# Three sequence mixers and a product-key expert layer for 512 tokens

A Trainium2 kernel in Tile, and a series of changes to it. Each change is traced through the code, then its result is given.

The kernel runs three sequence mixers (`nsa`, `dil`, `mixer2`) over a resident tile `x`, then a product-key expert layer over 512 tokens. Most projection weights and activations are split into high and low float32r parts, which `mm3` multiplies in three TensorE passes accumulating in PSUM; ScalarE and VectorE evacuate PSUM and share the elementwise work with GpSimd. In the expert layer `route` picks 16 experts per head: token tile 0 gathers its expert rows by indirect DMA, while `gates` turns the picks of tokens 128 to 511 into dense gate tables through one-hot matmuls. A last loop over expert pairs scales the expert activations by these gates and accumulates into six PSUM tiles. Pools with tagged slots and automatically derived dependencies order everything, and `issue_after` queues the gathers' VectorE work behind chosen instructions.

## The inputs

The reference program's inputs, by name, type and shape:

~~~text
x: float32 [1, 512, 1024]
c: float32 [1, 1024]
norm_g: float32 [2, 1024]
ada_w: float32 [2, 1024, 3072]
ada_b: float32 [2, 3072]
nsa_w_in: float32 [1, 1024, 2864]
nsa_pe_k: float32 [1, 32, 64]
nsa_pe_v: float32 [1, 32, 64]
nsa_ck_w1: float32 [1, 2048, 256]
nsa_ck_w2: float32 [1, 256, 64]
nsa_cv_w1: float32 [1, 2048, 256]
nsa_cv_w2: float32 [1, 256, 64]
nsa_w_out: float32 [1, 1024, 1024]
dil_w_in: float32 [1, 1024, 4096]
dil_w_out: float32 [1, 1024, 1024]
final_g: float32 [1024]
c_2: float32 [1, 1024]
positions_2: int32 [1, 512]
ada_w_2: float32 [1, 1024, 6144]
ada_b_2: float32 [1, 6144]
norm1_g_2: float32 [1, 1024]
w_in_2: float32 [1, 1024, 2304]
q_norm_g_2: float32 [1, 64]
k_norm_g_2: float32 [1, 64]
sinks_2: float32 [1, 8]
conv_w_2: float32 [1, 3, 512]
attn_out_g_2: float32 [1, 512]
conv_out_g_2: float32 [1, 512]
w_out_2: float32 [1, 1024, 1024]
norm2_g_2: float32 [1, 1024]
peer_wq_2: float32 [1, 1024, 2048]
peer_subkeys_2: float32 [1, 8, 2, 128, 128]
peer_u_2: float32 [1, 16384, 1024]
peer_v_2: float32 [1, 16384, 1024]
~~~

## The kernel

This version passes the check below. Parts that the changes do not touch are left out, as marked.

~~~python
from contextlib import ExitStack
import numpy as np
import concourse.bass as bass
import concourse.tile as tile
from concourse import mybir
F32 = mybir.dt.float32
F32R = mybir.dt.float32r
BF16 = mybir.dt.bfloat16
F16 = mybir.dt.float16
I32 = mybir.dt.int32
U32 = mybir.dt.uint32
U16 = mybir.dt.uint16
AF = mybir.ActivationFunctionType
ALU = mybir.AluOpType
AX = mybir.AxisListType
PSUM = bass.MemoryType.PSUM
P = 128
T = 512
NT = T // P
D = 1024
KD = D // P
CW = 256
NE = 128
NEG = -1e30
def pack(w, widths):
    out, c = [], 0
    for n in widths:
        out.append(w[:, c:c + n].reshape(KD, P, n).transpose(1, 0, 2).reshape(-1))
        c += n
    assert c == w.shape[1]
    return np.concatenate(out)
def cols(v):
    return v.reshape(-1, P).T
NSA_W = [CW] * 3 + [48] + [CW] * 8
DIL_W = [CW] * 16
B2_W = [CW] * 9
def constants():
# ... lines 38 to 51 left out
    c["mcmp"] = cm.reshape(NT, P, 32).transpose(1, 0, 2).astype(b16)
    inv = (10000.0 ** (-np.arange(32, dtype=np.float32) / np.float32(32))).astype(np.float32)
    ang = (np.arange(T, dtype=np.float32)[:, None] * inv[None, :]).astype(np.float32).astype(np.float64)
    co, si = np.cos(ang).astype(np.float32).T, np.sin(ang).astype(np.float32).T
    c["rope"] = np.stack([np.tile(co, (4, 1)), np.tile(si, (4, 1))], 1)
    pm = np.zeros((P, P), np.float32)
# ... lines 58 to 69 left out
    c["io16"] = np.broadcast_to(np.arange(P)[:, None], (P, P, 8)).astype(np.float16)
    c["io50"] = np.broadcast_to(np.arange(50), (P, 50)).astype(np.uint16)
    c["invf"] = np.broadcast_to(10000.0 ** (-np.arange(0, 64, 2, dtype=np.float32) / np.float32(64)), (P, 32)).astype(np.float32)
    return c
def prep(x, c, norm_g, ada_w, ada_b, nsa_w_in, nsa_pe_k, nsa_pe_v, nsa_ck_w1, nsa_ck_w2, nsa_cv_w1,
# ... lines 75 to 118 left out
def body(tc, i, o):
    nc = tc.nc
    V, A, G, TE, S = nc.vector, nc.scalar, nc.gpsimd, nc.tensor, nc.sync
    ctx = ExitStack()
    def pool(name, bufs, st=None, **k):
        if "space" not in k:
            k["reuse_waits"] = "tile"
        return (st or ctx).enter_context(tc.tile_pool(name=name, bufs=bufs, **k))
# ... lines 127 to 137 left out
    def load_const(name, shape, dt=F32, pl=None, src=None):
        t = (pl or cp).tile(shape, dt, name="c_" + name)
        S.dma_start(t, i[name] if src is None else src)
        return t
    xst = ExitStack()
    x = pool("xp", 1, xst, side="right").tile([P, NT, D], F32, name="x")
    c1 = load_const("c1", [P, KD])
    for t in range(NT):
        S.dma_start(x[:, t, :], i["x"][t * P:(t + 1) * P, :])
    adab = [load_const(f"ab{l}", [P, 24]) for l in range(2)]
    ng = [load_const(f"ng{l}", [P, KD]) for l in range(2)]
    last = {}
    def behind(*names):
        st = ExitStack()
        for n in names:
            if n in last:
                st.enter_context(tc.issue_after(last[n].ins))
        return st
    ident = load_const("ident", [P, P])
    ones = cp.tile([P, P], F32, name="ones")
    V.memset(ones, 1.0)
    A.activation(c1, c1, AF.Silu)
    def rsqrt_(dst, v, n):
        h = sm.tile([P, n], I32, name="rs_h", tag="rs_h")
        V.tensor_scalar(h, v.bitcast(I32), 1, None, op0=ALU.logical_shift_right)
        y = sm.tile([P, n], F32, name="rs_y", tag="rs_y")
        V.tensor_scalar(y.bitcast(I32), h, -1.0, float(0x5F3759DF), op0=ALU.mult, op1=ALU.add)
        for it in range(3):
            a_ = sm.tile([P, n], F32, name="rs_a", tag="rs_a")
            V.scalar_tensor_tensor(a_, y, -0.5, v, op0=ALU.mult, op1=ALU.mult)
            b_ = sm.tile([P, n], F32, name="rs_b", tag="rs_b")
            V.tensor_mul(b_, a_, y)
            y2 = dst if it == 2 else sm.tile([P, n], F32, name="rs_y", tag="rs_y")
            V.scalar_tensor_tensor(y2, b_, 1.5, y, op0=ALU.add, op1=ALU.mult)
            y = y2
    def chunks(src, widths):
        r, off = [], 0
        for n in widths:
            r.append((src[off:off + P * KD * n].rearrange("(p k n) -> p k n", p=P, k=KD), n))
            off += P * KD * n
        return r
    def load_raw(view, n):
        r = wraw.tile([P, KD, CW], F32, name="wr", tag="wr")
        if n == 0:
            r = r.rearrange("p (e k) n -> p e (k n)", e=2)
            S.dma_start(r, view)
            return r
        S.dma_start(r[:, :, :n], view)
        return r
    def load_split(view, n, lo_eng=None, wait=True, r=None):
        r = load_raw(view, n) if r is None else r
        hi = wsp.tile([P, KD, CW], F32R, name="whi", tag="whi")
        lo = wsp.tile([P, KD, CW], F32R, name="wlo", tag="wlo")
        with behind(*("stats", "scaled", "hi") if wait else ()):
            A.activation(hi[:, :, :n], r[:, :, :n], AF.Copy)
            (lo_eng or V).tensor_tensor(lo[:, :, :n], r[:, :, :n], hi[:, :, :n].bitcast(F32), op=ALU.subtract)
        return hi, lo
    def mm3(ps, sh, sl, mh, ml, first, last):
        TE.matmul(ps, sh, mh, start=first, stop=False)
        TE.matmul(ps, sh, ml, start=False, stop=False)
        TE.matmul(ps, sl, mh, start=False, stop=last)
    def gemm_T(hT, w, nblk, evac):
        hh, hl = hT
        for b in range(nblk):
            ps = psm.tile([P, T], F32, name="mmps", tag="mm")
            sl = slice(b * P, (b + 1) * P)
            for k in range(KD):
                mm3(ps, w[0][:, k, sl], w[1][:, k, sl], hh[:, k, :], hl[:, k, :], k == 0, k == KD - 1)
            evac(b, ps)
    def bank(t):
        return psm.tile([P, T], F32, name="mmps", tag="mm") if t < 2 else pss.tile([P, T], F32, name="sp", tag="sp")
    def gemm_N(hT, w, n, evac, order=None, wide=False):
        hh, hl = hT
        for t in range(NT):
            ps = bank(t if wide else 0)
            sl = slice(t * P, (t + 1) * P) if order is None else order(t)
            for k in range(KD):
                mm3(ps[:, :n], hh[:, k, sl], hl[:, k, sl], w[0][:, k, :n], w[1][:, k, :n], k == 0, k == KD - 1)
            evac(t, ps[:, :n])
    def ada_steps(*mods):
        ada_run(mods, [load_raw(m.views[m.n][0], CW) for m in mods])
    def ada_run(mods, rs):
        accs = [sm.tile([P, CW], F32, name="adacc", tag="adacc") for _ in mods]
# ... lines 221 to 230 left out
    class Cols:
        def __init__(self, views, ccol, bias, name):
            self.views, self.ccol, self.bias, self.n = views, ccol, bias, 0
            self.out = cp.tile([P, KD], F32, name=name)
        def put(self, acc):
            ps = pst.tile([P, T], F32, name="tps", tag="tps")
            for b in range(2):
                TE.matmul(ps[:, b:b + 1], acc[:, b * P:(b + 1) * P], ones[:, 0:1], start=True, stop=True)
            sl = slice(2 * self.n, 2 * self.n + 2)
            V.tensor_add(self.out[:, sl], ps[:, 0:2], self.bias[:, sl])
        def step(self, w):
            ps = psm.tile([P, T], F32, name="mmps", tag="mm")
            for k in range(KD):
                TE.matmul(ps[0:1, :CW], self.ccol[:, k:k + 1], w[:, k, :], start=k == 0, stop=k == KD - 1)
            row = sm.tile([P, CW], F32, name="adacc", tag="adacc")[0:1]
            A.activation(row, ps[0:1, :CW], AF.Copy)
            pt = pst.tile([P, T], F32, name="tps", tag="tps")
# ... lines 248 to 252 left out
    class Rows:
        def __init__(self, views, ccol, bias_row):
            self.views, self.ccol, self.n = views, ccol, 0
            self.out = gp.tile([P, D], F32, name="gate", tag="gate")
            with behind("loads"):
                S.dma_start(self.out, bias_row.to_broadcast([P, D]))
        def put(self, acc):
            ps = pst.tile([P, T], F32, name="tps", tag="tps")
            TE.matmul(ps[:, :CW], ones, acc, start=True, stop=True)
            sl = slice(self.n * CW, (self.n + 1) * CW)
            V.tensor_add(self.out[:, sl], self.out[:, sl], ps[:, :CW])
    ssq = [cp.tile([P, NT, 4], F32, name=f"ssq{j}") for j in range(2)]
    def square_sum(t, c, j=0):
        scr = sm.tile([P, CW], F32, name="sqs", tag="sqs", bufs=2)
        return A.activation(scr, x[:, t, c * CW:(c + 1) * CW], AF.Square, accum_out=ssq[j][:, t, c:c + 1])
    def rstd_x(fin, t0, t1):
        nt = t1 - t0
        ts = slice(t0, t1)
        pre = sm.tile([P, 2, NT], F32, name="np", tag="np")[:, :, :nt]
        V.reduce_sum(pre[:, 0], ssq[0][:, ts, 0:3], axis=AX.X)
        V.tensor_scalar(pre[:, 0], pre[:, 0], 1.0 / D, 1e-6, op0=ALU.mult, op1=ALU.add)
        v = sm.tile([P, 2 * NT], F32, name="nv", tag="nv")
# ... lines 275 to 282 left out
        r = sm.tile([P, 2 * NT], F32, name="nr", tag="nr")
        rsqrt_(r[:, :n], v[:, :n], n)
        return r[:, n - nt:n], r[:, :nt]
    def new_hT():
        return (hp.tile([P, KD, T], F32R, name="hTh", tag="hTh"), hp.tile([P, KD, T], F32R, name="hTl", tag="hTl"))
    def split(hi, lo, f):
        A.activation(hi, f, AF.Copy)
        return V.tensor_sub(lo, f, hi.bitcast(F32))
    def adaln(sh, sc, g, nat=None, fin=False, w0=None):
        with tc.tile_pool(name="nrm", bufs=1, reuse_waits="tile") as npool:
            y = npool.tile([P, NT, D], F32, name="y")
            late = sh.n < 4
            if late:
                rs, first_w = [], None
                for n in range(4):
                    if n == 3:
                        first_w = load_split(*w0, lo_eng=G, wait=False)
                    for m in (sc, sh):
                        if n == 2:
                            rs.append(load_raw(m.views[n][0], CW))
                        else:
                            rs.append(npool.tile([P, KD, CW], F32, name="wr", tag="wr", bufs=5))
# ... lines 305 to 317 left out
            if late:
                yT = npool.tile([P, KD, T], F32, name="yT")
                for k in range(KD):
                    ps = pst.tile([P, T], F32, name="tps", tag="tps")
# ... lines 322 to 324 left out
            a_ = sm.tile([P, KD], F32, name="amod", tag="amod", bufs=1)
            hT = new_hT()
            for n in range(4):
# ... lines 328 to 332 left out
                for k in (2 * n, 2 * n + 1):
                    if late:
                        src = yT[:, k, :]
                    else:
                        src = (pst.tile([P, T], F32, name="tps", tag="tps") if k % 5 < 2 else pss.tile([P, T], F32, name="sp", tag="sp"))
                        for t in range(NT):
                            TE.transpose(src[:, t * P:(t + 1) * P], y[:, t, k * P:(k + 1) * P], ident)
                    f = npool.tile([P, T], F32, name="hf", tag="hf", bufs=2)
                    if k % 2:
                        A.activation(f, src, AF.Identity, scale=a_[:, k:k + 1], bias=sh.out[:, k:k + 1])
                    else:
                        V.tensor_scalar(f, src, a_[:, k:k + 1], sh.out[:, k:k + 1], op0=ALU.mult, op1=ALU.add)
# ... lines 345 to 347 left out
                    if nat is not None:
                        ps = pst.tile([P, T], F32, name="tps", tag="tps")
# ... lines 350 to 352 left out
    def rope_T(src, dst, scl, wk, tab, rotr=None):
        ps = pst.tile([P, T], F32, name="tps", tag="tps")
        if rotr is None:
            TE.matmul(ps, rot, src, start=True, stop=True)
        else:
            sh = wk.tile([P, T], F32R, name="rsh", tag="rt2")
            sl = wk.tile([P, T], F32R, name="rsl", tag="rt1")
            split(sh, sl, src)
            TE.matmul(ps, rotr, sh, start=True, stop=False)
            TE.matmul(ps, rotr, sl, start=False, stop=True)
        t1 = wk.tile([P, T], F32, name="rt1", tag="rt1")
        t2 = wk.tile([P, T], F32, name="rt2", tag="rt2")
        G.tensor_tensor(t1, src, tab[:, 0, :], op=ALU.mult)
        V.tensor_mul(t2, ps, tab[:, 1, :])
        if dst is None:
            V.tensor_add(t1, t1, t2)
            return t1
        if scl == 1.0:
            V.tensor_add(dst, t1, t2)
        else:
            V.tensor_add(t1, t1, t2)
            A.activation(dst, t1, AF.Copy, scale=scl)
    def add_x(t, c, v, eng):
        csl = slice(c * CW, (c + 1) * CW)
        eng.tensor_tensor(x[:, t, csl], x[:, t, csl], v, op=ALU.add)
        q = square_sum(t, c)
        if c == 3:
            last["stats"] = q
    def proj_out(oT, wname, gate):
        for c, v_ in enumerate(chunks(i[wname], [CW] * 4)):
            w = load_split(*v_)
            csl = slice(c * CW, (c + 1) * CW)
            def ev(t, ps):
                tmp = sm.tile([P, CW], F32, name="po", tag="adacc")
                V.tensor_mul(tmp, ps, gate[:, csl])
                eng = V if c == 3 and t >= 2 else G
                add_x(t, c, tmp, eng)
            gemm_N(oT, w, CW, ev, wide=True)
    HS = [slice(0, 64), slice(64, P)]
    flip = [0]
    def evac(dst, src):
        flip[0] += 1
        if flip[0] % 4:
            A.activation(dst, src, AF.Copy)
        else:
            V.tensor_copy(dst, src)
    def banded(t0):
        return [(max(t - 1, 0) * P, min(t + 1, 2) * P, slice(t * P, (t + 1) * P)) for t in (t0, t0 + 1)]
    def probs(units, at, nm, den, r, extra=None, weight=None):
        bank = pss.tile([P, T], F32, name="sp", tag="sp")
# ... lines 403 to 425 left out
        pt = at.tile([P, T], F32, name="pt", tag="pt", bufs=4 if weight is None else 3)
# ... lines 427 to 429 left out
        if extra is not None:
            es = sm.tile([P, 2], F32, name="es", tag="es")[:, :len(units)]
# ... lines 432 to 437 left out
        tp = pst.tile([P, T], F32, name="tps", tag="tps")
# ... lines 439 to 442 left out
        pT = at.tile([P, T], F32, name="pT", tag="pT", bufs=3 if extra is None else 2)
        evac(pT[:, :off[-1]], tp[:, :off[-1]])
        return lambda j, kb: pT[:, off[j] + kb * P:off[j] + (kb + 1) * P]
    def transpose_blocks(pt, n, at, use_act, wid=T):
        tp = pst.tile([P, T], F32, name="tps", tag="tps")
        for kb in range(n // P):
            TE.transpose(tp[:, kb * P:(kb + 1) * P], pt[:, kb * P:(kb + 1) * P], ident)
        pT = at.tile([P, wid], F32, name="pT", tag="pT", bufs=3)
        if use_act:
            A.activation(pT[:, :n], tp[:, :n], AF.Copy)
        else:
            V.tensor_copy(pT[:, :n], tp[:, :n])
        return pT
# ... lines 456 to 459 left out
    for t in range(NT):
        scr = wsp.tile([P, KD, CW], F32R, name="whi", tag="wlo" if t < 2 else "whi").bitcast(F32).rearrange("p a b -> p (a b)")[:, :D]
# ... lines 462 to 483 left out
    def nsa():
# ... lines 485 to 489 left out
        kk = ap.tile([P, 2, 2, 2, T], F32R, name="kk")
        vn = ap.tile([P, NT, 256], F32, name="vn")
        kbd = ap.tile([P, 2, 64], F32, name="kbd")
        vbd = ap.tile([P, 2, 256], F32, name="vbd")
        zg = ap.tile([P, NT, 48], F32, name="zg")
        gw4 = ap.tile([P, 4], F32, name="gw4")
# ... lines 496 to 501 left out
        kc = cpool.tile([P, 2, 2, T], F32, name="kc")
        def evc(b, ps):
            tmp = wk.tile([P, T], F32, name="kctmp", tag="rt1")
            A.activation(tmp, ps, AF.Copy)
            A.activation(kc[0:64, b, 0, :], tmp[0:64, :], AF.Copy)
            S.dma_start(kc[0:64, b, 1, :], tmp[64:128, :])
            S.dma_start(kc[64:128, b, 0, 0:T - 1], tmp[0:64, 1:T])
            A.activation(kc[64:128, b, 1, 0:T - 1], tmp[64:128, 1:T], AF.Copy)
# ... lines 510 to 512 left out
        def evk(b, ps):
            tmp = cpool.tile([P, T], F32, name="kctmp", tag="rt3", bufs=2)
            A.activation(tmp, ps, AF.Copy)
            kr = rope_T(tmp, None, 1.0, wk, tab)
            for g in range(2):
                A.activation(kk[HS[g], g, b, 0, :], kr[HS[g]], AF.Copy)
                V.tensor_sub(kk[HS[g], g, b, 1, :], kr[HS[g]], kk[HS[g], g, b, 0, :].bitcast(F32))
                A.activation(kk[HS[1 - g], g, b], kk[HS[g], g, b].bitcast(F32), AF.Copy)
# ... lines 521 to 524 left out
        for b, nm in enumerate("kv"):
            w2 = load_const("w2" + nm, [P, 2, 64], F32, cpool)
            pe = load_const("pe" + nm, [P, 16], F32, cpool)
            blk = cpool.tile([P, 16, 2, 31], F32, name="blk", tag="blk")
# ... lines 529 to 532 left out
            hid = cpool.tile([P, 2, 2, 32], F32, name="hid", tag="hid")
            V.memset(hid, 0.0)
            hps = [pst.tile([P, T], F32, name="tps", tag="tps") for _ in range(2)]
            for l in range(16):
                if l % 4 == 0:
                    w1 = cpool.tile([P, 4, 256], F32, name="w1", tag="w1", bufs=2)
# ... lines 539 to 544 left out
            ps = pst.tile([P, T], F32, name="tps", tag="tps")
            if nm == "k":
                w2d = cpool.tile([P, 2, 2, 64], F32, name="w2d")
# ... lines 548 to 554 left out
            else:
                hr = cpool.tile([P, 2, 2, 4, 32], F32, name="hr")
# ... lines 557 to 570 left out
        zps = psm.tile([P, T], F32, name="mmps", tag="mm")
        for k in range(KD):
            mm3(zps[:48], w[0][:, k, :48], w[1][:, k, :48], hT[0][:, k, :], hT[1][:, k, :], k == 0, k == KD - 1)
        zs = cpool.tile([48, T], F32, name="zs")
        A.activation(zs, zps[:48], AF.Sigmoid)
        tp = pst.tile([P, T], F32, name="tps", tag="tps")
# ... lines 577 to 582 left out
        oTf = op.tile([P, KD, T], F32, name="oTf")
        gv = lambda t, br: zg[:, t, :].rearrange("p (h b) -> p h b", b=3)[:, :, br]
        for c in range(4):
            half = c // 2
            hs = slice(4 * c, 4 * c + 4)
            qT = at.tile([P, 2, T], F32, name="qT", tag="qT", bufs=1)
            qs = []
            w = load_split(*ch[4 + 2 * c], lo_eng=G)
            def ev(b, ps):
                A.activation(qT[:, b, :], ps, AF.Copy)
                qr = rope_T(qT[:, b, :], None, 0.125, wk, tab)
                q_ = at.tile([P, 2, T], F32R, name="qs", tag="qs", bufs=3)
                for h in range(2):
                    A.activation(q_[HS[h], h, :], qr[HS[h]], AF.Copy, scale=0.125)
                    V.scalar_tensor_tensor(q_[HS[1 - h], h, :], qr[HS[h]], 0.125, q_[HS[h], h, :].bitcast(F32), op0=ALU.mult, op1=ALU.subtract)
                qs.append(q_)
            gemm_T(hT, w, 2, ev)
            zT = [at.tile([P, T], F32, name="zT", tag="zT", bufs=3) for _ in range(2)]
            w = load_split(*ch[5 + 2 * c], lo_eng=G)
            gemm_T(hT, w, 2, lambda b, ps: A.activation(zT[b], ps, AF.Silu))
            sp = pss.tile([P, NT, 4, 32], F32, name="sp", tag="sp")
# ... lines 604 to 608 left out
            mx = sm.tile([P, 16], F32, name="cmx", tag="cmx")
            V.reduce_max(mx, sv, axis=AX.X)
            V.tensor_scalar(mx, mx, -1e29, None, op0=ALU.max)
            pc = at.tile([P, T], F32, name="pt", tag="pt", bufs=3)
# ... lines 613 to 615 left out
            den = sm.tile([P, 16], F32, name="cden", tag="cden")
# ... lines 617 to 623 left out
            for b in range(2):
                ob = pso.tile([P, T], F32, name="ob", tag="ob")
                TE.matmul(ob, vbd[:, half, b * P:(b + 1) * P], pTc, start=True, stop=False, skip_group_check=True)
                for t in range(NT - 1, -1, -1):
# ... lines 628 to 633 left out
                    for u0 in range(0, 4, m):
                        us = allu[u0:u0 + m]
                        st_ = sm.tile([P, 3, 4], F32, name="st_", tag="st_")
# ... lines 637 to 656 left out
    def dil():
        st = ExitStack()
        ch = chunks(i["dilw"], DIL_W)
        w0 = load_split(*ch[0], wait=False)
        hT = adaln(shift[1], scale[1], ng[1])
        ap = pool("dl", 1, st)
        tab = load_const("rope", [P, 2, T], F32, ap)
        selt = load_const("selt", [P, 4, P], F32, ap)
        rotr = ap.tile([P, P], F32R, name="rotr")
        V.tensor_copy(rotr, rot)
        oTf = ap.tile([P, KD, T], F32, name="oTf")
        zT = ap.tile([P, KD, T], F32, name="zT")
        nms = ap.tile([P, NT, 16], F32, name="nms")
        dens = ap.tile([P, NT, 16], F32, name="dens")
# ... lines 671 to 673 left out
        NP = 6
        GR = ((0, 6), (6, 11), (11, 16))
        st0 = ap.tile([P, NT, 2, 3], F32, name="st0")
        stn = ap.tile([P, NT, 2, 3], F32, name="stn")
        todo = [m for m in (gate, sh1, sc1, sh2, sc2) for _ in range(4)]
        def ada_next(go=True):
            if go and todo:
                ada_steps(todo.pop(0))
        def group_stats(g):
# ... lines 683 to 685 left out
            e_ = at.tile([P, NT, 6], F32, name="ste", tag="ste")
# ... lines 687 to 691 left out
        def gated(k):
            f = wk.tile([P, T], F32, name="of", tag="rt1")
            V.tensor_mul(f, oTf[:, k, :], zT[:, k, :])
            split(oT[0][:, k, :], oT[1][:, k, :], f)
        cls = lambda r: slice(r, T, 4)
        for c in range(4):
            kr = at.tile([P, 2, T], F32, name="kr", tag="kr")
            qr = at.tile([P, 2, T], F32, name="qr", tag="qr")
            for dst, scl, cc in ((kr, 1.0, 0), (qr, 0.125, 1)):
                w = load_split(*ch[4 * c + cc]) if c + cc else w0
                def ev(b, ps):
                    tmp = at.tile([P, T], F32, name="kctmp", tag="pT", bufs=3)
                    A.activation(tmp, ps, AF.Copy)
                    rope_T(tmp, dst[:, b, :], scl, wk, tab, rotr)
                gemm_T(hT, w, 2, ev)
                ada_next()
            vn = at.tile([P, NT, CW], F32, name="vn", tag="vn")
# ... lines 709 to 712 left out
            else:
                def evv(b, ps):
                    tmp = at.tile([P, T], F32, name="vtmp", tag="pT", bufs=3)
                    A.activation(tmp, ps, AF.Copy)
                    tp = pst.tile([P, NT, P], F32, name="tps", tag="tps")
                    for t in range(NT):
                        TE.transpose(tp[:, t, :], tmp[:, cls(t) if b else slice(t * P, (t + 1) * P)], ident)
                    A.activation(vn[:, :, b * P:(b + 1) * P], tp, AF.Copy)
# ... lines 721 to 731 left out
            for b in range(2):
                pb = 2 * c + b
                ob = pso.tile([P, T], F32, name="ob", tag="ob")
                if 2 * pb < NP:
                    for t0 in (0, 2):
                        for h in range(2):
                            hd, rs = 2 * pb + h, HS[h]
                            us = banded(t0)
                            r = sm.tile([P, 2], F32, name="dr", tag="dr")
# ... lines 741 to 746 left out
                else:
                    ss = []
                    for h in range(2):
                        ss.append(pss.tile([P, NT, P], F32, name="sp", tag="sp"))
# ... lines 751 to 757 left out
                    for h in range(2):
                        hd = 2 * pb + h
                        V.tensor_reduce(nms[:, :, hd], ss[h], axis=AX.X, op=ALU.max, negate=True)
                        pt = at.tile([P, NT, P], F32, name="pt", tag="pt", bufs=4)
                        for r in range(NT):
                            A.activation(pt[:, r, :], ss[h][:, r, :], AF.Exp, bias=nms[:, r, hd:hd + 1], accum_out=dens[:, r, hd:hd + 1])
                        rr = sm.tile([P, NT], F32, name="drr", tag="drr")
# ... lines 765 to 778 left out
        for t in range(NT):
            ps = pst.tile([P, 2, 2], F32, name="tps", tag="tps")
# ... lines 781 to 785 left out
        gm = at.tile([P, NT], F32, name="gm", tag="gm", bufs=1)
        V.tensor_reduce(gm, stn[:, :, 0], axis=AX.X, op=ALU.min)
        al = at.tile([P, NT, 3], F32, name="al", tag="al", bufs=1)
# ... lines 789 to 795 left out
        fg = at.tile([P, D], F32, name="fg", tag="vn")
        S.dma_start(fg, i["fg"].to_broadcast([P, D]))
        rows = [[(k, slice(max(64 * (a_ - 2 * k), 0), min(64 * (b_ - 2 * k), P))) for k in range(a_ // 2, (b_ + 1) // 2)] for a_, b_ in GR]
        for c, v_ in enumerate(chunks(i["dilwo"], [CW] * 4)):
            w = load_split(*v_)
            csl = slice(c * CW, (c + 1) * CW)
            for t in range(NT):
                tsl = slice(t * P, (t + 1) * P)
                pa_ = bank(t)
                if t % 2 == 0:
                    pb_ = pst.tile([P, T], F32, name="tps", tag="tps")
# ... lines 807 to 810 left out
                tmp = sm.tile([P, CW], F32, name="po", tag="adacc")
# ... lines 812 to 823 left out
    def mixer2():
        st = ExitStack()
        ch = chunks(i["b2w"], B2_W)
        w0 = load_split(*ch[0], wait=False)
        hT = adaln(sh1, sc1, n1g, fin=True)
        ap = pool("m2", 1, st)
# ... lines 830 to 832 left out
        posi = ap.tile([P, NT], I32, name="posi")
        S.dma_start(posi, i["pos"])
        posf = ap.tile([P, NT], F32, name="posf")
        V.tensor_copy(posf, posi)
        invf = load_const("invf", [P, 32], F32, ap)
        qkg = ap.tile([P, 2, 2, 32], F32, name="qkg")
        S.dma_start(qkg.rearrange("p a b c -> p (a b c)"), i["qkg"].to_broadcast([P, P]))
        ang = ap.tile([P, NT, 32], F32, name="ang")
# ... lines 841 to 846 left out
        ki = ap.tile([P, NT, 32], I32, name="ki")
        V.tensor_scalar(ki, ang, float(np.float32(1.0 / tp2)), None, op0=ALU.mult)
        kf = ap.tile([P, NT, 32], F32, name="kf")
# ... lines 850 to 852 left out
        sn = ap.tile([P, 2, NT, 32], F32, name="sn")
        m_ = ap.tile([P, NT, 32], F32, name="m_")
        def wrap(a_):
            for thr, cmp, d_ in ((3.14159265, ALU.is_gt, -tp2), (-3.14159265, ALU.is_lt, tp2)):
                V.tensor_scalar(m_, a_, thr, d_, op0=cmp, op1=ALU.mult)
                V.tensor_add(a_, a_, m_)
            V.tensor_scalar(a_, a_, 3.1415925, -3.1415925, op0=ALU.min, op1=ALU.max)
# ... lines 860 to 864 left out
        ct = ap.tile([P, NT, 2, 2, 32], F32, name="ct")
        s_t = ap.tile([P, NT, 2, 2, 32], F32, name="s_t")
# ... lines 867 to 873 left out
        qk = ap.tile([P, NT, 10, 64], F32, name="qk", tag="qk")
        vn = ap.tile([P, NT, P], F32, name="vn")
# ... lines 876 to 879 left out
        def evkv(t, ps):
            A.activation(qk[:, t, 8:10, :].rearrange("p a b -> p (a b)"), ps[:, 0:P], AF.Copy)
            A.activation(vn[:, t, :], ps[:, P:], AF.Copy)
        gemm_N(hT, w, CW, evkv)
        ssq = ap.tile([P, NT * 10], F32, name="ssq")
        qT = ap.tile([P, 4, T], F32, name="qT", tag="qT")
        kT = ap.tile([P, 2, T], F32, name="kT")
        for t in range(NT):
            sq = wk.tile([P, 10, 64], F32, name="sq", tag="pr", bufs=1)
# ... lines 889 to 891 left out
        rq = ap.tile([P, NT * 10], F32, name="rq")
# ... lines 893 to 895 left out
        def conv(c):
            w = load_split(*ch[3 + c])
            def evcv(b, ps):
                bi, kind = divmod(2 * c + b, 3)
                if kind == 0:
                    cur["cc"] = wk.tile([P, T], F32, name="cc", tag="vcc", bufs=1)
                    A.activation(cur["cc"], ps, AF.Copy)
                elif kind == 1:
                    pr = wk.tile([P, T + 2], F32, name="pr", tag="pr", bufs=1)
                    V.memset(pr[:, 0:2], 0.0)
                    V.tensor_mul(pr[:, 2:], ps, cur["cc"])
                    y = wk.tile([P, T], F32, name="cy", tag="vcy", bufs=1)
# ... lines 908 to 916 left out
        for t in range(NT):
            qkr = wk.tile([P, 8, 64], F32, name="qkr", tag="qkr", bufs=1)
            kr = wk.tile([P, 2, 2, 64], F32, name="kr", tag="kr", bufs=1)
            V.tensor_tensor(qk[:, t], qk[:, t], rq[:, 10 * t:10 * t + 10].unsqueeze(2).to_broadcast([P, 10, 64]), op=ALU.mult)
            for j, (a_, b_) in enumerate(((0, 8), (8, 10))):
                nh = b_ - a_
                t1 = wk.tile([P, 8, 2, 32], F32, name="t1", tag="cc")
                t2 = wk.tile([P, 8, 2, 32], F32, name="t2", tag="cy", bufs=1)
# ... lines 925 to 935 left out
            for dst, src, nb in ((qT, qkr.rearrange("p (b h) f -> p b (h f)", h=2), 4), (kT, kr.rearrange("p g h f -> p g (h f)"), 2)):
                tp = pst.tile([P, 4, P], F32, name="tps", tag="tps")
# ... lines 938 to 940 left out
        rs2 = ap.tile([P, 2, NT], F32, name="rs2")
        sink = ap.tile([P, 8], F32, name="sink")
        S.dma_start(sink, i["sinks"].to_broadcast([P, 8]))
        nsink = ap.tile([P, 8], F32, name="nsink")
        V.tensor_scalar(nsink, sink, -1.0, None, op0=ALU.mult)
        og = load_const("og", [P, 8], F32, ap)
        aT = [ap.tile([P, 4, T], F32R, name="aT" + n) for n in "hl"]
        pcs = pst.tile([P, 2, NT], F32, name="tps", tag="tps")
        def branch(which, bi, f, dst):
            sq = wk.tile([P, T], F32, name="csq", tag="csum" if bi == 0 else "csq")
# ... lines 951 to 966 left out
        for p in range(4):
            ob = pso.tile([P, T], F32, name="ob", tag="ob")
            for t0 in (0, 2):
                for h in range(2):
                    hd, rs = 2 * p + h, HS[h]
                    us = banded(t0)
                    st_ = sm.tile([P, 3, 2], F32, name="st_", tag="st_")
# ... lines 974 to 981 left out
        mT += [ap.tile([P, 4, T], F32R, name="mTh", tag="qT"), ap.tile([P, 4, T], F32R, name="mTl", tag="qk")]
# ... lines 983 to 986 left out
        rr = ap.tile([P, 2 * NT], F32, name="rr")
        rsqrt_(rr, rv, 2 * NT)
        for c, v_ in enumerate(chunks(i["b2wo"], [CW] * 4)):
            w = load_split(*v_, wait=c > 0)
            csl = slice(c * CW, (c + 1) * CW)
            for t in range(NT):
# ... lines 993 to 999 left out
                tmp = sm.tile([P, CW], F32, name="po", tag="adacc")
                A.activation(tmp, pp[0], AF.Copy, scale=rr[:, t:t + 1])
                t2 = sm.tile([P, CW], F32, name="po", tag="adacc")
                V.scalar_tensor_tensor(t2, pp[1], rr[:, 4 + t:5 + t], tmp, op0=ALU.mult, op1=ALU.add)
                t3 = sm.tile([P, CW], F32, name="po", tag="adacc")
# ... lines 1005 to 1008 left out
    NH, TK = 8, 16
    ROWS = [(0, 1, 16), (1, 1, 8), (2, 1, 5), (3, 1, 4), (4, 1, 3), (5, 3, 2), (8, 8, 1)]
    NC = sum(n * l for _, n, l in ROWS)
    TB = 32
    ND = T - P
    NTD = ND // P
    NB = ND // TB
    NPR = NE // 2
    NSP = 32
    gat = pool("gather", 1)
    hn = gat.tile([P, D], F32, name="hn")
    wqc = chunks(i["wq"], [CW] * 8)
    wq0 = load_split(*wqc[0], wait=False)
    hT = adaln(sh2, sc2, n2g, nat=hn)
    xd = dp.tile([T, D], F32, name="xd")
# ... lines 1024 to 1026 left out
    gd = dp.tile([NB, P, P * TB], F32, name="gd")
    ad = dp.tile([NSP, P, 2 * ND], F32, name="ad")
    gate2 = Rows(aw2[20:24], c2, i["abg2"][5:6])
    idx = gat.tile([P, NH * TK], I32, name="idx")
    g0 = gat.tile([P, NH * TK], F32, name="g0")
    dots = gat.tile([P, NH * TK], F32, name="dots")
    def expert_act(pr, dst, lo_eng=None):
        w = load_split(i["u"][pr], CW, lo_eng)
        for e in range(2):
            ps = psm.tile([P, T], F32, name="mmps", tag="mm")
            sl = slice(e * P, (e + 1) * P)
            for k in range(KD):
                mm3(ps[:, :ND], w[0][:, k, sl], w[1][:, k, sl], hT[0][:, k, P:], hT[1][:, k, P:], k == 0, k == KD - 1)
            A.activation(dst[:, e, :], ps[:, :ND], AF.Gelu_apprx_tanh)
    NBUF = [3]
    ROWPOOLS = [pool("gatherw", 1)]
    rows_, turn = {}, [0]
    def new_rows():
        turn[0] += 1
        return ROWPOOLS[turn[0] % len(ROWPOOLS)].tile([P, D], F32, name="rows", tag="rows", bufs=3)
    def fetch(key, table, ix):
        r = new_rows()
        G.indirect_dma_start(out=r, out_offset=None, in_=table, in_offset=bass.IndirectOffsetOnAxis(ap=ix, axis=0))
        rows_[key] = r
    def gather_dot(n):
        r = rows_.pop(("u", n))
        V.scalar_tensor_tensor(r, r, 1.0, hn, op0=ALU.mult, op1=ALU.mult, accum_out=dots[:, n:n + 1])
    def gather_weights():
        A.activation(dots, dots, AF.Gelu_apprx_tanh)
        V.tensor_mul(dots, dots, g0)
    accs = []
    def gather_add(n):
        r = rows_.pop(("v", n))
        acc = accs[0]
        if n == 0:
            V.tensor_scalar(acc, r, dots[:, 0:1], None, op0=ALU.mult)
        else:
            V.scalar_tensor_tensor(acc, r, dots[:, n:n + 1], acc, op0=ALU.mult, op1=ALU.add)
    work = [(1, [(("u", n), i["un"], idx[:, n:n + 1])], gather_dot, (n,)) for n in range(P)]
    work += [(0, [], gather_weights, ())]
    work += [(1, [(("v", n), i["v"], idx[:, n:n + 1])], gather_add, (n,)) for n in range(P)]
    total = sum(w_[0] for w_ in work)
    fetched, done = [0, 0], [0, 0]
    def gather_to(goal):
        while done[0] < len(work) and done[1] < goal:
            while fetched[0] < len(work) and fetched[1] + work[fetched[0]][0] - done[1] <= NBUF[0]:
                for f in work[fetched[0]][1]:
                    fetch(*f)
                fetched[1] += work[fetched[0]][0]
                fetched[0] += 1
            n, _, fn, args = work[done[0]]
            fn(*args)
            done[0] += 1
            done[1] += n
    rt = ExitStack()
    rp = pool("route", 1, rt)
    rw = pool("routew", 2, rt)
    io16 = load_const("io16", [P, P, 8], F16, rp)
    io50 = load_const("io50", [P, NC], U16, rp)
    vals = rp.tile([P, NT, 16, TK], F32, name="vals")
    ids = rp.tile([P, NT, 16, TK], U16, name="ids")
    i0T = rp.tile([P, ND], F16, name="i0T")
    i1T = rp.tile([P, ND], F16, name="i1T")
    ghT = rp.tile([P, ND], F16, name="ghT")
    glT = rp.tile([P, ND], F32, name="glT")
    def top16(v16, ix16, src, n):
        scr = rw.tile([P, P], F32, name="scr", tag="scr")
        V.max(v16[:, 0:8], src)
        V.max_index(ix16[:, 0:8], v16[:, 0:8], src)
        V.match_replace(scr[:, :n], v16[:, 0:8], src, -3.0e38)
        V.max(v16[:, 8:16], scr[:, :n])
        V.max_index(ix16[:, 8:16], v16[:, 8:16], scr[:, :n])
    def scores(h):
        w = load_split(*wqc[h]) if h else wq0
        def ev(b, ps):
            m = 2 * h + b
            q = rw.tile([P, T], F32, name="pq", tag="ohp")
            A.activation(q, ps, AF.Copy)
            sk = rw.tile([P, P], F32, name="sk", tag="sk")
            S.dma_start(sk, i["skT"][:, m, :])
            sp = pss.tile([P, NT, P], F32, name="sp", tag="sp")
            for t in range(NT):
                TE.matmul(sp[:, t, :], q[:, t * P:(t + 1) * P], sk, start=True, stop=True)
            sc = rw.tile([P, NT, P], F32, name="sc", tag="oho")
            A.activation(sc, sp, AF.Copy)
            ix = rw.tile([P, NT, TK], U32, name="ix", tag="ix")
            for t in range(NT):
                top16(vals[:, t, m, :], ix[:, t, :], sc[:, t, :], P)
            V.tensor_scalar(ids[:, :, m, :], ix, 128.0 if b == 0 else 1.0, None, op0=ALU.mult)
        gemm_T(hT, w, 2, ev)
    def route(t):
        cand = rp.tile([P, NH, NC], F32, name="cand", tag="cand")
        cid = rp.tile([P, NH, NC], U16, name="cid", tag="cid")
        for src, dst in ((vals, cand), (ids, cid)):
            sv = src[:, t].rearrange("p (h s) k -> p h s k", s=2)
            off = 0
            for a_, n, l in ROWS:
                dv = dst[:, :, off:off + n * l].rearrange("p h (n l) -> p h n l", n=n)
                V.tensor_tensor(dv, sv[:, :, 0, a_:a_ + n].unsqueeze(3).to_broadcast([P, NH, n, l]),
                                sv[:, :, 1, 0:l].unsqueeze(2).to_broadcast([P, NH, n, l]), op=ALU.add)
                off += n * l
        top = rp.tile([P, NH, TK], F32, name="top", tag="top")
        pos = rp.tile([P, NH, TK], U32, name="pos", tag="pos")
        for h in range(NH):
            top16(top[:, h, :], pos[:, h, :], cand[:, h, :], NC)
        p16 = rp.tile([P, NH, TK], U16, name="p16", tag="p16")
        V.tensor_copy(p16, pos)
        cs = rp.tile([P, NH, TK], F32, name="cs", tag="cs")
        HB = 2
        for h in range(0, NH, HB):
            shp = [P, HB, TK, NC]
            hs = slice(h, h + HB)
            eq = rw.tile(shp, U16, name="eq", tag="eq")
            V.tensor_tensor(eq, p16[:, hs].unsqueeze(3).to_broadcast(shp), io50.unsqueeze(1).unsqueeze(1).to_broadcast(shp), op=ALU.is_equal)
            V.tensor_tensor(eq, eq, cid[:, hs].unsqueeze(2).to_broadcast(shp), op=ALU.mult)
            V.tensor_tensor(eq[:, :, :, 0:NC // 2], eq[:, :, :, 0:NC // 2], eq[:, :, :, NC // 2:], op=ALU.add)
            V.reduce_sum(cs[:, hs], eq[:, :, :, 0:NC // 2], axis=AX.X)
        e_ = rp.tile([P, NH, TK], F32, name="gexp", tag="gexp")
        V.tensor_tensor(e_, top, top[:, :, 0:1].to_broadcast([P, NH, TK]), op=ALU.subtract)
        A.activation(e_, e_, AF.Exp)
        den = sm.tile([P, NH], F32, name="gden", tag="gden")
        V.reduce_sum(den, e_, axis=AX.X)
        V.reciprocal(den, den)
        gt = rp.tile([P, NH * TK], F32, name="gt", tag="gt") if t else g0
        V.tensor_tensor(gt.rearrange("p (h k) -> p h k", h=NH), e_, den.unsqueeze(2).to_broadcast([P, NH, TK]), op=ALU.mult)
        csf = cs.rearrange("p h k -> p (h k)")
        if t == 0:
            V.tensor_copy(idx, csf)
            return
        ci = rp.tile([P, 3, NH * TK], I32, name="ci", tag="ci")
# ... lines 1157 to 1159 left out
        cf = rp.tile([P, 2, NH * TK], F32, name="cf", tag="cf")
        V.tensor_copy(cf, ci[:, 1:3])
        tp = pst.tile([P, 3, P], F32, name="tps", tag="tps")
        for n, src in enumerate((cf[:, 0], cf[:, 1], gt)):
            TE.transpose(tp[:, n, :], src, ident)
        tsl = slice((t - 1) * P, t * P)
        V.tensor_copy(i0T[:, tsl], tp[:, 0])
        V.tensor_copy(i1T[:, tsl], tp[:, 1])
        gs = rp.tile([P, P], F32, name="gs", tag="gs")
        A.activation(gs, tp[:, 2], AF.Copy, scale=1024.0)
        V.tensor_copy(ghT[:, tsl], gs)
        V.tensor_sub(glT[:, tsl], gs, ghT[:, tsl])
    def gates(tb):
        stg = rw.tile([P, P, TB], F32, name="stg", tag="stg")
        for q8 in range(TB // 8):
            t0 = tb * TB + 8 * q8
            bc = lambda a_: a_[:, t0:t0 + 8].unsqueeze(1).to_broadcast([P, P, 8])
            oh = [rw.tile([P, P, 8], F16, name="oh" + n, tag="oh" + n) for n in "pohl"]
            p_, o_, qh, ql = oh
            V.tensor_tensor(p_, io16, bc(i0T), op=ALU.is_equal)
            V.tensor_tensor(o_, io16, bc(i1T), op=ALU.is_equal)
            q = V.tensor_tensor(qh, o_, bc(ghT), op=ALU.mult)
            if tb >= 8 and q8 % 4 == 3:
                V.tensor_tensor(ql, o_, bc(glT), op=ALU.mult)
            elif q8 % 2:
                for n in range(8):
                    A.activation(ql[:, :, n], o_[:, :, n], AF.Copy, scale=glT[:, t0 + n:t0 + n + 1])
            else:
                G.tensor_tensor(ql, o_, bc(glT), op=ALU.mult)
            for q4 in range(2):
                ps = pss.tile([P, 4, P], F32, name="sp", tag="sp")
                for n in range(4):
                    j = 4 * q4 + n
                    TE.matmul(ps[:, n, :], qh[:, :, j], p_[:, :, j], start=True, stop=False)
                    TE.matmul(ps[:, n, :], ql[:, :, j], p_[:, :, j], start=False, stop=True)
                tl = 8 * q8 + 4 * q4
                A.activation(stg[:, :, tl:tl + 4], ps.rearrange("p t i -> p i t"), AF.Copy, scale=1.0 / 1024)
        A.dma_start(gd[tb], stg.rearrange("p i t -> p (i t)"))
        with tc.issue_after(q.ins):
            gather_to(max(0, min(tb, 8) - 4) * 3)
    ahead = [0]
    def act_ahead(n):
        for _ in range(n):
            pr = ahead[0]
            if pr >= NSP:
                return
            ahead[0] += 1
            if gate2.n < 4:
                ada_steps(gate2)
            a_ = rw.tile([P, 2, ND], F32, name="aout", tag="aout")
            expert_act(pr, a_, G)
            A.dma_start(ad[pr], a_.rearrange("p a b -> p (a b)"))
    for h in range(NH):
        scores(h)
        if h % 2:
            act_ahead(1)
    for t in range(NT):
        route(t)
        act_ahead(1)
        if t:
            for tb in range(P // TB):
                gates((t - 1) * (P // TB) + tb)
                act_ahead(2)
    act_ahead(NSP)
    rt.close()
    ROWPOOLS.append(pool("gatherw2", 1))
    NBUF[0] = 6
    pp = pool("peer", 2)
    pa = pool("peeracc", 1)
    acc = pa.tile([P, D], F32, name="acc")
# ... lines 1230 to 1239 left out
    sums = [pl.tile([P, 512], F32, name=tg, tag=tg) for pl, tg in ((pss, "sp"),) * 3 + ((pst, "tps"),) * 2 + ((pso, "ob"),)]
    def x_rows(t):
        xr = new_rows()
        S.dma_start(xr, xd[t * P:(t + 1) * P, :])
        return xr
    def half_out(t, s_, xr, ps, eng):
        sl = slice(s_ * 512, s_ * 512 + 512)
        z = pp.tile([P, 512], F32, name="half", tag="pa")
        V.tensor_mul(z, ps, gate2.out[:, sl])
        eng.tensor_tensor(xr[:, sl], xr[:, sl], z, op=ALU.add)
        S.dma_start(o["out"][t * P:(t + 1) * P, sl], xr[:, sl])
    for step, pr in enumerate(order):
        end = step == len(order) - 1
        a_ = pp.tile([P, 2, ND], F32, name="pa", tag="pa")
        if pr < NSP:
            S.dma_start(a_.rearrange("p a b -> p (a b)"), ad[pr])
        else:
            expert_act(pr, a_)
        if pr % 2 == 0:
            g4 = pp.tile([P, NB, 4, TB], F32, name="pg", tag="pg", bufs=3)
            S.dma_start(g4.rearrange("p b i t -> p b (i t)"), gd[:, :, 2 * pr * TB:(2 * pr + 4) * TB].rearrange("b p n -> p b n"))
        g_ = g4[:, :, 2 * (pr % 2):2 * (pr % 2) + 2, :]
        vr = load_raw(i["v"][2 * pr * P:(2 * pr + 2) * P].rearrange("(e p) d -> p e d", e=2), 0)
        vh, vl = [], []
        for e in range(2):
            vh.append(pp.tile([P, D], F32R, name="vh", tag="vh", bufs=4))
            vl.append(pp.tile([P, D], F32R, name="vl", tag="vl", bufs=4))
            A.activation(vh[e], vr[:, e, :], AF.Copy)
            G.tensor_tensor(vl[e], vr[:, e, :], vh[e].bitcast(F32), op=ALU.subtract)
        wh = pp.tile([P, 2, ND], F32R, name="wh", tag="wh")
        wl = pp.tile([P, 2, ND], F32R, name="wl", tag="wl")
        pace = []
        def paced(q):
            pace.append(q)
            with tc.issue_after(q.ins):
                gather_to(early + (total - early) * (sum(cost[:step]) + len(pace) / 4 * cost[step]) / fin)
        for e in range(2):
            av = a_[:, e, :].rearrange("p (b t) -> p b t", t=TB)
            paced(V.tensor_tensor(av, av, g_[:, :, e, :], op=ALU.mult))
            A.activation(wh[:, e, :], a_[:, e, :], AF.Copy)
            paced(V.tensor_sub(wl[:, e, :], a_[:, e, :], wh[:, e, :].bitcast(F32)))
        if end:
            gather_to(2 * total)
            xrs = [x_rows(t) for t in range(NT)]
            for s_ in range(2):
                half_out(0, s_, xrs[0], acc[:, s_ * 512:s_ * 512 + 512], G)
        for t in range(NTD):
            tsl = slice(t * P, (t + 1) * P)
            for s_ in range(2):
                dsl = slice(s_ * 512, s_ * 512 + 512)
                for e in range(2):
                    mm3(sums[2 * t + s_], wh[:, e, tsl], wl[:, e, tsl], vh[e][:, dsl], vl[e][:, dsl], step == 0 and e == 0, end and e == 1)
                if end:
                    half_out(t + 1, s_, xrs[t + 1], sums[2 * t + s_], G if t == 0 and s_ == 0 else V)
    ctx.close()
def kernel(**inputs):
    import concourse.bacc as bacc
    from concourse.bass_utils import run_bass_kernel_spmd
    nc = bacc.Bacc("TRN2", target_bir_lowering=False, num_devices=1)
    data = prep(**{k: np.asarray(v) for k, v in inputs.items()})
    arrays, ins = {}, {}
    for name, a in data.items():
        arrays[f"in_{name}_dram"] = a
        ins[name] = nc.dram_tensor(f"in_{name}_dram", a.shape, mybir.dt.from_np(a.dtype), kind="ExternalInput").ap()
    outs = {"out": nc.dram_tensor("out_0_dram", (T, D), F32, kind="ExternalOutput").ap()}
# ... lines 1305 to 1309 left out
~~~

## The check

Each version is built for the chip and then run in the instruction-level simulator with its race detector on. The run must end, and the outputs must be finite and agree with the reference within bounds. A version can fail by a data race (a PSUM bank conflict among them), a semaphore race, a deadlock, NaN or inf, wrong values, a read of memory that it has not written, or a refusal by the build. The simulator fills memory that was never written with NaN and refuses most reads of bytes that still belong to an earlier tile. Tile gives a tile its slot at its first write; tiles of one tag take their slots in the order in which the code first writes them, while other ready work may be reordered; a deadlock over slots is found when the kernel is built.

## Change 1, to the kernel above

~~~diff
--- before.py
+++ after.py
@@ -67,7 +67,7 @@
         for r in range(4):
             selt[m, r, 4 * (m % 32) + r] = 1.0
     c["selt"] = selt
-    c["io16"] = np.broadcast_to(np.arange(P)[:, None], (P, P, 8)).astype(np.float16)
+    c["io16"] = np.broadcast_to(np.arange(P), (P, 8, P)).astype(np.float16)
     c["io50"] = np.broadcast_to(np.arange(50), (P, 50)).astype(np.uint16)
     c["invf"] = np.broadcast_to(10000.0 ** (-np.arange(0, 64, 2, dtype=np.float32) / np.float32(64)), (P, 32)).astype(np.float32)
     return c
@@ -1081,14 +1081,15 @@
     rt = ExitStack()
     rp = pool("route", 1, rt)
     rw = pool("routew", 2, rt)
-    io16 = load_const("io16", [P, P, 8], F16, rp)
+    io16 = load_const("io16", [P, 8, P], F16, rp)
     io50 = load_const("io50", [P, NC], U16, rp)
     vals = rp.tile([P, NT, 16, TK], F32, name="vals")
     ids = rp.tile([P, NT, 16, TK], U16, name="ids")
-    i0T = rp.tile([P, ND], F16, name="i0T")
-    i1T = rp.tile([P, ND], F16, name="i1T")
-    ghT = rp.tile([P, ND], F16, name="ghT")
+    i0T = rp.tile([P, ND, 2], F16, name="i0T")
+    i1T = rp.tile([P, ND, 2], F16, name="i1T")
+    ghT = rp.tile([P, ND, 2], F16, name="ghT")
     glT = rp.tile([P, ND], F32, name="glT")
+    glT2 = rp.tile([P, ND, 2], F16, name="glT2")
     def top16(v16, ix16, src, n):
         scr = rw.tile([P, P], F32, name="scr", tag="scr")
         V.max(v16[:, 0:8], src)
@@ -1136,7 +1137,7 @@
         for h in range(0, NH, HB):
             shp = [P, HB, TK, NC]
             hs = slice(h, h + HB)
-            eq = rw.tile(shp, U16, name="eq", tag="eq")
+            eq = rw.tile(shp, U16, name="eq", tag="eq", bufs=1)
             V.tensor_tensor(eq, p16[:, hs].unsqueeze(3).to_broadcast(shp), io50.unsqueeze(1).unsqueeze(1).to_broadcast(shp), op=ALU.is_equal)
             V.tensor_tensor(eq, eq, cid[:, hs].unsqueeze(2).to_broadcast(shp), op=ALU.mult)
             V.tensor_tensor(eq[:, :, :, 0:NC // 2], eq[:, :, :, 0:NC // 2], eq[:, :, :, NC // 2:], op=ALU.add)
@@ -1163,35 +1164,36 @@
         for n, src in enumerate((cf[:, 0], cf[:, 1], gt)):
             TE.transpose(tp[:, n, :], src, ident)
         tsl = slice((t - 1) * P, t * P)
-        V.tensor_copy(i0T[:, tsl], tp[:, 0])
-        V.tensor_copy(i1T[:, tsl], tp[:, 1])
+        twice = lambda z: z.unsqueeze(2).to_broadcast([P, P, 2])
+        V.tensor_copy(i0T[:, tsl], twice(tp[:, 0]))
+        V.tensor_copy(i1T[:, tsl], twice(tp[:, 1]))
         gs = rp.tile([P, P], F32, name="gs", tag="gs")
         A.activation(gs, tp[:, 2], AF.Copy, scale=1024.0)
-        V.tensor_copy(ghT[:, tsl], gs)
-        V.tensor_sub(glT[:, tsl], gs, ghT[:, tsl])
+        V.tensor_copy(ghT[:, tsl], twice(gs))
+        V.tensor_sub(glT[:, tsl], gs, ghT[:, tsl, 0])
+        V.tensor_copy(glT2[:, tsl], twice(glT[:, tsl]))
     def gates(tb):
         stg = rw.tile([P, P, TB], F32, name="stg", tag="stg")
         for q8 in range(TB // 8):
             t0 = tb * TB + 8 * q8
-            bc = lambda a_: a_[:, t0:t0 + 8].unsqueeze(1).to_broadcast([P, P, 8])
-            oh = [rw.tile([P, P, 8], F16, name="oh" + n, tag="oh" + n) for n in "pohl"]
+            bc = lambda a_: a_[:, t0:t0 + 8].unsqueeze(2).to_broadcast([P, 8, P // 2, 2])
+            pairs = lambda z: z.rearrange("p t (k s) -> p t k s", s=2)
+            oh = [rw.tile([P, 8, P], F16, name="oh" + n, tag="oh" + n) for n in "pohl"]
             p_, o_, qh, ql = oh
-            V.tensor_tensor(p_, io16, bc(i0T), op=ALU.is_equal)
-            V.tensor_tensor(o_, io16, bc(i1T), op=ALU.is_equal)
-            q = V.tensor_tensor(qh, o_, bc(ghT), op=ALU.mult)
-            if tb >= 8 and q8 % 4 == 3:
-                V.tensor_tensor(ql, o_, bc(glT), op=ALU.mult)
-            elif q8 % 2:
+            V.tensor_tensor(pairs(p_), pairs(io16), bc(i0T), op=ALU.is_equal)
+            V.tensor_tensor(pairs(o_), pairs(io16), bc(i1T), op=ALU.is_equal)
+            q = V.tensor_tensor(pairs(qh), pairs(o_), bc(ghT), op=ALU.mult)
+            if q8 % 2:
+                V.tensor_tensor(pairs(ql), pairs(o_), bc(glT2), op=ALU.mult)
+            else:
                 for n in range(8):
-                    A.activation(ql[:, :, n], o_[:, :, n], AF.Copy, scale=glT[:, t0 + n:t0 + n + 1])
-            else:
-                G.tensor_tensor(ql, o_, bc(glT), op=ALU.mult)
+                    A.activation(ql[:, n, :], o_[:, n, :], AF.Copy, scale=glT[:, t0 + n:t0 + n + 1])
             for q4 in range(2):
                 ps = pss.tile([P, 4, P], F32, name="sp", tag="sp")
                 for n in range(4):
                     j = 4 * q4 + n
-                    TE.matmul(ps[:, n, :], qh[:, :, j], p_[:, :, j], start=True, stop=False)
-                    TE.matmul(ps[:, n, :], ql[:, :, j], p_[:, :, j], start=False, stop=True)
+                    TE.matmul(ps[:, n, :], qh[:, j, :], p_[:, j, :], start=True, stop=False)
+                    TE.matmul(ps[:, n, :], ql[:, j, :], p_[:, j, :], start=False, stop=True)
                 tl = 8 * q8 + 4 * q4
                 A.activation(stg[:, :, tl:tl + 4], ps.rearrange("p t i -> p i t"), AF.Copy, scale=1.0 / 1024)
         A.dma_start(gd[tb], stg.rearrange("p i t -> p (i t)"))
~~~

The change stores the one-hot tiles of `gates` token-major, keeps `i0T`, `i1T`, `ghT` and a new fp16 `glT2` as duplicated pairs, moves the `ql` products off GpSimd, and gives `eq` one buffer. Two things are to be checked: whether the `bc` and `pairs` views match each token's scalar with its row of `io16`, and whether the enlarged `route` tiles fit in SBUF beside the single-buffered `eq`.

`np.broadcast_to(np.arange(P), (P, 8, P))` holds i at [p, t, i], matching the `[P, 8, P]` tile. `pairs` splits the last axis into 64 pairs, so `pairs(io16)` is 2k+s at [t, k, s]. `bc` widens eight tokens to `[P, 8, P // 2, 2]`; element [t, k, s] reads copy s of token t0+t, and `twice` made both copies equal. Each token's scalar therefore meets its own 128 indices, and `qh[:, j, :]` and `p_[:, j, :]` are token j's matmul operands. `glT2` rounds to fp16, but `o_` is 0 or 1 and `ql` is fp16, so the products are the same.

Three tiles grow by 768 bytes per partition and `glT2` adds 1,536. `eq` is 2·16·50·2 = 3,200 bytes, now once; each ends at its `reduce_sum`, which needs no later `eq`. With 32-byte padding, pool "route"'s printed tiles take 24,288 bytes and "routew" 61,056: 85,344. After `rt.close()` the same space takes "gatherw2" (12,288), "peer" (69,632) and `acc` (4,096): 86,016, more than the route pools need.

Verdict: it passes the check.

Result: the version passed the check.

## Change 2, to the kernel above

~~~diff
--- before.py
+++ after.py
@@ -1207,7 +1207,7 @@
             if gate2.n < 4:
                 ada_steps(gate2)
             a_ = rw.tile([P, 2, ND], F32, name="aout", tag="aout")
-            expert_act(pr, a_, G)
+            expert_act(pr, a_)
             A.dma_start(ad[pr], a_.rearrange("p a b -> p (a b)"))
     for h in range(NH):
         scores(h)
@@ -1260,24 +1260,21 @@
             S.dma_start(g4.rearrange("p b i t -> p b (i t)"), gd[:, :, 2 * pr * TB:(2 * pr + 4) * TB].rearrange("b p n -> p b n"))
         g_ = g4[:, :, 2 * (pr % 2):2 * (pr % 2) + 2, :]
         vr = load_raw(i["v"][2 * pr * P:(2 * pr + 2) * P].rearrange("(e p) d -> p e d", e=2), 0)
-        vh, vl = [], []
-        for e in range(2):
-            vh.append(pp.tile([P, D], F32R, name="vh", tag="vh", bufs=4))
-            vl.append(pp.tile([P, D], F32R, name="vl", tag="vl", bufs=4))
-            A.activation(vh[e], vr[:, e, :], AF.Copy)
-            G.tensor_tensor(vl[e], vr[:, e, :], vh[e].bitcast(F32), op=ALU.subtract)
+        vh = pp.tile([P, 2, D], F32R, name="vh", tag="vh")
+        vl = pp.tile([P, 2, D], F32R, name="vl", tag="vl")
+        A.activation(vh, vr, AF.Copy)
         wh = pp.tile([P, 2, ND], F32R, name="wh", tag="wh")
         wl = pp.tile([P, 2, ND], F32R, name="wl", tag="wl")
         pace = []
         def paced(q):
             pace.append(q)
             with tc.issue_after(q.ins):
-                gather_to(early + (total - early) * (sum(cost[:step]) + len(pace) / 4 * cost[step]) / fin)
-        for e in range(2):
-            av = a_[:, e, :].rearrange("p (b t) -> p b t", t=TB)
-            paced(V.tensor_tensor(av, av, g_[:, :, e, :], op=ALU.mult))
-            A.activation(wh[:, e, :], a_[:, e, :], AF.Copy)
-            paced(V.tensor_sub(wl[:, e, :], a_[:, e, :], wh[:, e, :].bitcast(F32)))
+                gather_to(early + (total - early) * (sum(cost[:step]) + len(pace) / 3 * cost[step]) / fin)
+        paced(V.tensor_sub(vl, vr, vh.bitcast(F32)))
+        av = a_.rearrange("p e (b t) -> p e b t", t=TB)
+        paced(V.tensor_tensor(av, av, g_.rearrange("p b e t -> p e b t"), op=ALU.mult))
+        A.activation(wh, a_, AF.Copy)
+        paced(V.tensor_sub(wl, a_, wh.bitcast(F32)))
         if end:
             gather_to(2 * total)
             xrs = [x_rows(t) for t in range(NT)]
@@ -1288,7 +1285,7 @@
             for s_ in range(2):
                 dsl = slice(s_ * 512, s_ * 512 + 512)
                 for e in range(2):
-                    mm3(sums[2 * t + s_], wh[:, e, tsl], wl[:, e, tsl], vh[e][:, dsl], vl[e][:, dsl], step == 0 and e == 0, end and e == 1)
+                    mm3(sums[2 * t + s_], wh[:, e, tsl], wl[:, e, tsl], vh[:, e, dsl], vl[:, e, dsl], step == 0 and e == 0, end and e == 1)
                 if end:
                     half_out(t + 1, s_, xrs[t + 1], sums[2 * t + s_], G if t == 0 and s_ == 0 else V)
     ctx.close()
~~~

The change moves low-part subtractions from GpSimd to VectorE, merges the per-expert `vh`, `vl`, `wh` and `wl` work into whole-tile instructions, and paces `gather_to` by three steps. Two things are to be checked: whether the merged views of `a_`, `g_` and `vr` pair the same elements as before, and whether gathers queued behind the `vl` subtraction leave an instruction order free of slot deadlock.

`load_raw(..., 0)` returns `vr` as [P, 2, 1024], so element (e, d) goes to (e, d) of `vh` and `vl`, and `vh[:, e, dsl]` names what `vh[e][:, dsl]` named. `a_` becomes [P, 2, 12, 32] over (e, b, t); `g_`, stored as (b, e, t), is permuted to the same axes. Each product pairs the former elements. Two 8,192-byte buffers replace four of 4,096.

`issue_after` adds edges only for instructions on VectorE, the engine of `q`; the fetches run on GpSimd. The `vl` subtraction needs `vr`, `vh` and a `vl` slot, which the matmuls of two steps earlier release. Those matmuls need `wh`, `wl`, `vh` and `vl`; none reads `rows`, `dots` or `acc`, so no paced instruction waits for a gather.

A gather needs its own fetched row, earlier gathers' results and a paced instruction. Its fetch needs one of the three row slots of its pool, released by an earlier row's gather. Every wait leads to an earlier row or to work outside the gathers, so no circle forms. The third goal equals the former fourth, and `gather_to(2 * total)` drains the list.

Verdict: it passes the check.

Result: the version passed the check.

## Change 3, to the kernel above

~~~diff
--- before.py
+++ after.py
@@ -1136,7 +1136,7 @@
         for h in range(0, NH, HB):
             shp = [P, HB, TK, NC]
             hs = slice(h, h + HB)
-            eq = rw.tile(shp, U16, name="eq", tag="eq")
+            eq = rw.tile(shp, U16, name="eq", tag="eq", bufs=1)
             V.tensor_tensor(eq, p16[:, hs].unsqueeze(3).to_broadcast(shp), io50.unsqueeze(1).unsqueeze(1).to_broadcast(shp), op=ALU.is_equal)
             V.tensor_tensor(eq, eq, cid[:, hs].unsqueeze(2).to_broadcast(shp), op=ALU.mult)
             V.tensor_tensor(eq[:, :, :, 0:NC // 2], eq[:, :, :, 0:NC // 2], eq[:, :, :, NC // 2:], op=ALU.add)
~~~

The change gives the `eq` tile in `route` one buffer in place of the two of pool `routew`. Two things are to be checked: whether every access to one `eq`, up to the `reduce_sum` into `cs`, is ordered before the next iteration's first write, and whether no instruction that must run before that slot's release depends on the next `eq`.

Each pass of `for h in range(0, NH, HB)` touches its `eq` in four VectorE instructions. `is_equal` writes it first, the multiply by `cid` rewrites it, the add folds columns 25 to 49 onto 0 to 24, and `V.reduce_sum(cs[:, hs], ...)` reads the folded half. The slot's release depends on all four, and the next `is_equal`, being a first write, waits for that release. `cs` is a separate tile of pool "route", so the sums outlive `eq`. No access can meet the next pass's bytes.

There are 4 passes in each of 4 calls of `route`, 16 tiles through one slot in code order. A holder's remaining inputs are `cid`, made before the loop, and `eq` itself; `p16` and `io50` were used by the first write. The only other wait is for the slot of `cs`, at a call's first `reduce_sum`. The former `cs` belongs to the preceding call, whose four `eq` tiles precede this one in the tag's order. None of its readers needs a later `eq`. Every wait points backwards, so the single slot is always handed on.

Verdict: it passes the check.

Result: the version passed the check.

## Change 4, on top of change 1

~~~diff
--- before.py
+++ after.py
@@ -67,7 +67,7 @@
         for r in range(4):
             selt[m, r, 4 * (m % 32) + r] = 1.0
     c["selt"] = selt
-    c["io16"] = np.broadcast_to(np.arange(P), (P, 8, P)).astype(np.float16)
+    c["io16"] = np.broadcast_to(np.arange(P)[:, None], (P, P, 8)).astype(np.float16)
     c["io50"] = np.broadcast_to(np.arange(50), (P, 50)).astype(np.uint16)
     c["invf"] = np.broadcast_to(10000.0 ** (-np.arange(0, 64, 2, dtype=np.float32) / np.float32(64)), (P, 32)).astype(np.float32)
     return c
~~~

The change builds the host array `io16` in shape (P, P, 8) with the index along the middle axis, leaving the device code as it is. Two things are to be checked: whether the array's shape is one that the DMA in `load_const` accepts for the `[P, 8, P]` tile, and whether `pairs(io16)` in `gates` holds the index along its last two axes for every token.

`load_const("io16", [P, 8, P], F16, rp)` copies the array with one `S.dma_start`. The host side is now (P, P, 8) and the tile [P, 8, P]; both have 128 partitions of 1,024 contiguous fp16 elements, 2,048 bytes each. The amounts agree, so the copy goes through and keeps flat order within each partition.

Source element [p, i, j] sits at flat position 8i+j and holds i, so position f holds f // 8. Tile element [p, t, c] sits at f = 128t+c and therefore holds 16t + c // 8, where the comparison needs c. In `pairs(io16)`, token row t carries only the indices 16t to 16t+15, each eight times.

In `V.tensor_tensor(pairs(p_), pairs(io16), bc(i0T), op=ALU.is_equal)` an index outside its row's sixteen matches no column, and one inside matches eight consecutive columns. `o_` fails in the same way. A slot keeps its gate only if both indices fall in that range, and then marks 64 experts. `gates` covers tokens 128 to 511, so their gate tables, and the output rows summed from them, are wrong.

Verdict: it gives wrong values.

Result: the version gave wrong values.

~~~text
output 0 (1, 512, 1024): relative error 1.118e+00 (under 2e-2 is asked for); farthest at (0, 234, 130): 221.66705322265625 for -29.296995162963867
~~~
